# A change to a kernel

A Trainium2 kernel in raw Bass. Each change is traced through the code before it is run; then its result is given, and at the end why.

## The inputs

From the reference program:

~~~python
D_MODEL = 1024
BATCH = 1
SEQ = 128
DEPTH = 1
DEC_BATCH = 1
DEC_SEQ = 512
PAST_LEN = 128
F32 = jnp.float32
GRID_W = 64
D_MIX = 512
A_HEADS = 8
A_HD = 64
A_LORA_W = 64
A_LORA_A = 64
A_LORA_G = 128
B_HEADS = 8
B_HD = 64
WIN_R = 8
WIN_C = 16
C_GROUP = 16
C_GROUPS = D_MIX // C_GROUP
C_STATE = 64
N_EXPERTS = 64
TOP_K = 8
N_GROUPS = 8
TOPK_GROUPS = 4
D_EXPERT = 128
D_SHARED = 128
ROUTED_SCALE = 2.5
LN_EPS = 1e-5
GN_EPS = 64e-5
NEG = -1e30
Q_BLOCK = 128
DN_ALPHA = (2 * DEPTH) ** 0.25
DN_BETA = (8 * DEPTH) ** -0.25
A_COLS = 3 * D_MIX + 2 * A_LORA_W + 2 * A_LORA_A + A_LORA_G
IN_COLS = A_COLS + 3 * D_MIX + D_MIX + 3 * D_MODEL
kernel_name = 'hybrid_rwkv7_natten_s5_moe_diffusion_step'
~~~

The reference program's inputs, by name, type and shape:

~~~text
x_prompt: float32 [1, 128, 1024]
x_sample: float32 [1, 512, 1024]
c: float32 [1, 1024]
cache_na_k: float32 [1, 1, 8, 128, 64]
cache_na_v: float32 [1, 1, 8, 128, 64]
state_rwkv: float32 [1, 1, 2, 8, 64, 64]
state_s5_re: float32 [1, 1, 2, 32, 64]
state_s5_im: float32 [1, 1, 2, 32, 64]
c_ctx: float32 [1024]
w_ada: float32 [1, 1024, 6144]
b_ada: float32 [1, 6144]
w_in: float32 [1, 1024, 7040]
rwkv_mu: float32 [1, 1920]
rwkv_w0: float32 [1, 2, 512]
rwkv_w2: float32 [1, 2, 64, 512]
rwkv_a0: float32 [1, 2, 512]
rwkv_a2: float32 [1, 2, 64, 512]
rwkv_g2: float32 [1, 128, 512]
rwkv_kk: float32 [1, 512]
rwkv_ka: float32 [1, 512]
rwkv_rk: float32 [1, 512]
rwkv_gn_g: float32 [1, 512]
rwkv_gn_b: float32 [1, 512]
na_rpb: float32 [1, 8, 15, 31]
s5_a_re: float32 [1, 2, 32, 64]
s5_a_im: float32 [1, 2, 32, 64]
s5_log_dt: float32 [1, 2, 32]
s5_b_re: float32 [1, 32, 64, 16]
s5_b_im: float32 [1, 32, 64, 16]
s5_c_re: float32 [1, 32, 16, 64]
s5_c_im: float32 [1, 32, 16, 64]
s5_d: float32 [1, 512]
s5_w_glu: float32 [1, 512, 512]
s5_b_glu: float32 [1, 512]
w_branch: float32 [1, 3, 512, 1024]
w_out: float32 [1, 1024, 1024]
ln1_g: float32 [1, 1024]
ln1_b: float32 [1, 1024]
router_w: float32 [1, 1024, 64]
router_bias: float32 [1, 64]
exp_w_gate: float32 [1, 64, 1024, 128]
exp_w_up: float32 [1, 64, 1024, 128]
exp_w_down: float32 [1, 64, 128, 1024]
sh_w_gate: float32 [1, 1024, 128]
sh_w_up: float32 [1, 1024, 128]
sh_w_down: float32 [1, 128, 1024]
ln2_g: float32 [1, 1024]
ln2_b: float32 [1, 1024]
~~~

## The kernel

This version passes the check below. Parts that the changes do not touch are left out, as marked.

~~~python
import math
import itertools
from contextlib import ExitStack
import concourse.bass as bass
from concourse import mybir
from concourse.alu_op_type import AluOpType as ALU
F32 = mybir.dt.float32
F32R = mybir.dt.float32r
I32 = mybir.dt.int32
U32 = mybir.dt.uint32
ACT = mybir.ActivationFunctionType
AX = mybir.AxisListType
ds = bass.ds
P = 128
D = 1024
KT = D // P
TS, TP = 512, 128
N = TS + TP
NT = N // P
MIX = 512
MT = MIX // P
HEADS, HD = 8, 64
# ... lines 23 to 29 left out
ALPHA = 2.0 ** 0.25
LN_EPS, GN_EPS = 1e-5, 64e-5
E_N, E_F, TOPK = 64, 128, 8
EGROUPS, TOPG = 8, 4
# ... lines 34 to 42 left out
class Chain:
    def __init__(self, eng, sem, base=0):
        self.eng, self.sem, self.base, self.n = eng, sem, base, 0
    def __call__(self, ins):
        self.n += 1
        ins.then_inc(self.sem, 1)
        self.eng.wait_ge(self.sem, self.base + self.n)
# ... lines 50 to 53 left out
        last = mm(out[b], l[:, b], r, start=start, stop=stop)
    return last
def sems(nc, m, names):
    new = [nc.alloc_semaphore(name) for name in names.split()]
    m.phase_sems += new
    return new
# ... lines 60 to 97 left out
def s5_cmul(eng, link, out_re, out_im, xr, xi, yr, yi, t, negate_im=False):
# ... lines 99 to 111 left out
def front_phase(nc, m, a):
    with ExitStack() as ctx:
        def sb(name, shape, dt=F32):
            return ctx.enter_context(nc.sbuf_tensor(name, shape, dt))
        def pb(name, shape):
            return ctx.enter_context(nc.psum_tensor(name, shape, F32))
# ... lines 118 to 133 left out
        def s5b(name, shape):
            return s5c.enter_context(nc.sbuf_tensor(name, shape, F32))
# ... lines 136 to 144 left out
        rows = s5b("s5_rows", [P, P])
# ... lines 146 to 169 left out
        (m.s_c, m.s_x, m.s_b0, m.s_b1, m.s_w0, m.s_w1, m.s_w2, m.s_w3, m.s_a0, m.s_a1, m.s_ident, m.s_pcol_mm, m.s_pcol,
         m.s_silu, m.s_ada, m.s_mod, m.s_xt_mm, m.s_ht, m.s_z_mm, m.s_z_act, m.s_z_dve, m.s_ad_mm, m.s_z_out0,
         m.s_z_out1, m.s_pad, m.s_mu, m.s_nb, m.s_zs, m.s_sh, m.s_kp_mm, m.s_kp, m.s_kp_out, m.s_v_mm, m.s_v_sb, m.s_v_out0,
         m.s_v_out1, m.s_nv_out, m.s_cm, m.s_cm_mm, m.s_cmT, m.s_cm_out, m.s_late, m.s_part, m.s_adr, m.s_adt, m.s_cc, m.s_cc_mm, m.s_ht2) = sems(
# ... lines 174 to 176 left out
        (m.s_p5, m.s_p5c, m.s_d5, m.s_p5b, m.s_p5_mm, m.s_c5_mm, m.s_pc, m.s_csb, m.s_dt, m.s_sin, m.s_exps, m.s_dve5,
         m.s_pl5, m.s_bb, m.s_msk0, m.s_msk, m.s_vt, m.s_at, m.s_at_mm, m.s_at_sb, m.s_at_o0, m.s_at_o1, m.s_at_o2, m.s_at_o3, m.s_t_mm, m.s_tm,
         m.s_t_sb, m.s_vt_out, m.s_tt_out) = sems(
            nc, m, "s_p5 s_p5c s_d5 s_p5b s_p5_mm s_c5_mm s_pc s_csb s_dt s_sin s_exps s_dve5 s_pl5 s_bb s_msk0 s_msk s_vt "
            "s_at s_at_mm s_at_sb s_at_o0 s_at_o1 s_at_o2 s_at_o3 s_t_mm s_tm s_t_sb s_vt_out s_tt_out")
        (m.r_w, m.r_st, m.r_pool, m.r_blk, m.r_lev, m.r_st_mm, m.r_sm, m.r_act, m.r_kk, m.r_sq, m.r_n_mm, m.r_rt, m.r_dve,
         m.r_kkn, m.r_lora, m.r_mm, m.r_sg, m.r_bd, m.r_kd, m.r_v_mm, m.r_v_sb, m.r_v_o0, m.r_v_o1, m.r_o0, m.r_o1, m.r_o2,
         m.r_o3, m.r_bo0, m.r_bo1, m.r_spill, m.r_km) = sems(
# ... lines 185 to 216 left out
        with nc.Block() as block:
# ... lines 218 to 316 left out
            def _(pool):
# ... lines 318 to 323 left out
                for n, name in enumerate(("s5_a_re", "s5_a_im", "state_s5_re", "state_s5_im")):
                    pool.dma_start(rows[32 * n:32 * n + 32, :], a[name].rearrange("d (j e) p -> (d j) (e p)", e=2)).then_inc(m.s_p5, 16)
# ... lines 326 to 362 left out
                first, second = table(0), table(1)
# ... lines 364 to 382 left out
            def _(pe):
# ... lines 384 to 478 left out
                turn(px[1][:, 0:P], rows[:], m.ident[:]).then_inc(m.s_p5_mm, 1)
# ... lines 480 to 667 left out
            def _(dve):
# ... lines 669 to 754 left out
                first, second = table(0), table(1)
# ... lines 756 to 880 left out
def s5_scan(nc, m, a):
    NSL = 2 * NC
    with ExitStack() as ctx:
        def sb(name, shape):
            return ctx.enter_context(nc.sbuf_tensor(name, shape, F32))
# ... lines 886 to 890 left out
        (m.s_la0, m.s_la1, m.s_la2, m.s_la3, m.s_lt, m.s_u_mm, m.s_u_sb, m.s_zz_mm, m.s_zz_sb, m.s_x5, m.s_y5_mm, m.s_y5_sb, m.s_f5_mm, m.s_f5_sb,
         m.s_ge5, m.s_glu_mm, m.s_glu_sb, m.s_glu_w, m.s_out5, m.s_fin_mm, m.s_fin_sb, m.s_du5, m.s_yc5, m.s_ut_mm,
         m.s_ut_sb, m.s_wt_sb) = sems(
            nc, m, "s_la0 s_la1 s_la2 s_la3 s_lt s_u_mm s_u_sb s_zz_mm s_zz_sb s_x5 s_y5_mm s_y5_sb s_f5_mm s_f5_sb s_ge5 s_glu_mm s_glu_sb "
            "s_glu_w s_out5 s_fin_mm s_fin_sb s_du5 s_yc5 s_ut_mm s_ut_sb s_wt_sb")
        def pb(name, shape):
            return ctx.enter_context(nc.psum_tensor(name, shape, F32))
# ... lines 898 to 908 left out
        (m.g5_mm, m.g5_sg, m.g5_o0, m.g5_o1) = sems(nc, m, "g5_mm g5_sg g5_o0 g5_o1")
# ... lines 910 to 1025 left out
        with nc.Block() as block:
# ... lines 1027 to 1039 left out
            def _(pe):
# ... lines 1041 to 1076 left out
                for f in range(MT):
# ... lines 1078 to 1081 left out
                    for b, sl in ((0, slice(0, TS)), (1, slice(TS, N))):
                        for k in range(MT):
                            if f == 0 and b == 0:
                                pe.wait_ge(m.s_ge5, k + 1)
                            last = nc.tensor.matmul(ps_gate[f % 2][:, b, 0:sl.stop - sl.start], glu_w[:, k, f * P:(f + 1) * P], y_f[:, k, sl],
# ... lines 1087 to 1143 left out
def rwkv_phase(nc, m, a):
    with ExitStack() as ctx:
        def sb(name, shape):
            return ctx.enter_context(nc.sbuf_tensor(name, shape, F32))
# ... lines 1148 to 1151 left out
        m.f_w, m.f_gn = sems(nc, m, "f_w f_gn")
# ... lines 1153 to 1161 left out
def gate_lane(nc, m, a, ctx):
# ... lines 1163 to 1166 left out
    m.b_mm, m.b_sg, m.b_o0, m.b_o1 = sems(nc, m, "b_mm b_sg b_o0 b_o1")
# ... lines 1168 to 1211 left out
def attention_lane(nc, m, a, ctx):
    QT = TS // P
    SCALE = HD ** -0.5
    HSLOTS = 3 * NT
    def sb(name, shape):
        return ctx.enter_context(nc.sbuf_tensor(name, shape, F32))
# ... lines 1218 to 1230 left out
    (m.n_ck, m.n_cv, m.n_rpb, m.n_rp0, m.n_rp, m.n_rpw, m.n_rev, m.n_lo, m.n_msk, m.n_tlo, m.n_thi, m.n_in0, m.n_in1,
     m.n_ck_mm, m.n_ckT, m.n_sc, m.n_lk, m.n_st, m.n_ex, m.n_tr, m.n_pA, m.n_pD, m.n_pv, m.n_o, m.n_rc, m.n_yt, m.n_yz,
     m.n_w0, m.n_w1) = sems(
# ... lines 1234 to 1247 left out
    def sp_lane(sp):
# ... lines 1249 to 1271 left out
        for i in range(NT + 1):
            yield
            if i:
                sp.wait_ge(m.n_yz, i)
                t = slice((i - 1) * P, i * P)
# ... lines 1277 to 1279 left out
    def pool_lane(pool):
# ... lines 1281 to 1284 left out
        for h in heads():
            for o in range(HSLOTS):
                if h + 1 < HEADS and o == 6:
                    pool.wait_ge(m.n_rev, 16 * (h + 2))
                    lo = rev[:, :, WIN_C:GRID_W]
                    nc.gpsimd.affine_select(out=lo, in_=lo, compare_op=ALU.is_ge, fill=NEG, base=WIN_C // 2 + GRID_W - WIN_C - 1,
# ... lines 1291 to 1293 left out
                    nc.gpsimd.affine_select(out=hi, in_=hi, compare_op=ALU.is_ge, fill=NEG, base=WIN_C // 2 - GRID_W,
                                            pattern=[[0, NDR], [1, GRID_W - WIN_C]], channel_multiplier=1).then_inc(m.n_msk, 1)
                yield
    def weighted(n):
        h, i = n // NT, n % NT
        b, hc = h // 2 % 2, slice((h % 2) * HD, (h % 2 + 1) * HD)
# ... lines 1300 to 1306 left out
    def pe_lane(pe):
# ... lines 1308 to 1317 left out
        for h in range(HEADS):
            q, hr = h // 2, slice((h % 2) * HD, (h % 2 + 1) * HD)
# ... lines 1320 to 1358 left out
        V = nc.vector
# ... lines 1360 to 1401 left out
    def act_lane(act):
# ... lines 1403 to 1410 left out
        for h in range(HEADS):
            for i in range(NT):
# ... lines 1413 to 1418 left out
                sl = slice(0, TS + P) if i < QT else slice(TS, TS + P)
                A(p_sb[:, sl], s_sb[:, sl], ACT.Exp, bias=nmax[:], accum_out=rsum[:]).then_inc(m.n_ex, 1)
# ... lines 1421 to 1431 left out
def rwkv_units(nc, m, a):
# ... lines 1433 to 1435 left out
    with ExitStack() as ctx:
        def sb(name, shape):
            return ctx.enter_context(nc.sbuf_tensor(name, shape, F32))
# ... lines 1439 to 1453 left out
        mv = sb("rc_mv", [P, 4, HEADS])
# ... lines 1455 to 1458 left out
        (m.c_vt, m.c_sg, m.c_ab, m.c_in, m.c_one, m.c_cs, m.c_d, m.c_ex, m.c_stage, m.c_gr, m.c_L, m.c_gd, m.c_y1, m.c_xd, m.c_x1, m.c_lj, m.c_g,
         m.c_gsb, m.c_yg, m.c_xg, m.c_yup, m.c_xup, m.c_kb_mm, m.c_kb, m.c_bo_mm, m.c_bo, m.c_stz, m.c_sts, m.c_rh_mm,
         m.c_rh, m.c_u_mm, m.c_un, m.c_y_mm, m.c_y, m.c_s_mm, m.c_s, m.c_st, m.c_sum, m.c_mu, m.c_yc, m.c_sq, m.c_sqs,
         m.c_var, m.c_pow, m.c_nrm, m.c_gn) = sems(
# ... lines 1463 to 1473 left out
        half = [slice(e * HD, (e + 1) * HD) for e in range(2)]
# ... lines 1475 to 1478 left out
        with nc.Block() as block:
            @block.sync
            def _(sp):
                fill = Lane(t_sp(sp), g_sp(sp))
                def load(n):
                    t = slice(chunk(n) * P, (chunk(n) + 1) * P)
# ... lines 1485 to 1508 left out
            def _(pe):
# ... lines 1510 to 1512 left out
                for n in range(UNITS):
# ... lines 1514 to 1516 left out
                    rows, cols = coupling(d)
# ... lines 1518 to 1530 left out
                    for q in range(MT):
                        for e in range(2):
                            mm(bank[2 + e][rows, q, HD:P], a_[half[e], q, rows], b_[half[e], q, cols], start=True, stop=True)
                            for own in (cols, rows):
# ... lines 1535 to 1564 left out
                    for j in range(LJ):
                        for g in range(2):
# ... lines 1567 to 1574 left out
                            for q in range(MT):
                                if j == LJ - 1:
                                    last = mm(bank[g][rows, q, 0:HD], lc[rows, g, q, :], yi[rows, g, q, :], start=True, stop=True)
# ... lines 1578 to 1597 left out
                        for g in range(2):
# ... lines 1599 to 1608 left out
                            for q in range(MT):
                                if j == LJ - 1:
                                    yg = mm(bank[g][cols, q, 0:HD], xi[rows, g, q, :], gg[rows, g, q, :], start=True, stop=True)
# ... lines 1612 to 1633 left out
                    for e in range(2):
                        for q in range(MT):
                            last = mm(u_ps[rows, e, q, :], yx[:, e, q, :], rhs[:, e, q, :], start=True, stop=True)
# ... lines 1637 to 1656 left out
            def _(dve):
# ... lines 1658 to 1666 left out
                def centred(n):
                    dve.wait_ge(m.c_cs, n * 2 + 1)
                    V.tensor_tensor(dm[:], cs[:], cs[:, :, P // 2 - 1:P // 2].to_broadcast([P, MT, P]), ALU.subtract).then_inc(m.c_cs, 1)
                def shifted(n):
                    dve.wait_ge(m.c_cs, n * 2 + 2)
                    V.tensor_tensor(dp[:], dm[:], sig[:], ALU.subtract).then_inc(m.c_d, 1)
                def sums(n):
                    dve.wait_ge(m.c_y, n * 2 + 2)
                    V.tensor_reduce(mv[:, 0], ys[:], AX.X, ALU.add).then_inc(m.c_sum, 1)
                    dve.wait_ge(m.c_sum, n + 1)
                    V.tensor_scalar(mv[:, 1], mv[:, 0], 1.0 / HD, None, ALU.mult).then_inc(m.c_mu, 1)
                def squares(n):
                    dve.wait_ge(m.c_sq, n + 1)
                    V.tensor_reduce(mv[:, 2], yq[:], AX.X, ALU.add).then_inc(m.c_sqs, 1)
                    dve.wait_ge(m.c_sqs, n + 1)
                    V.tensor_scalar(mv[:, 3], mv[:, 2], 1.0 / HD, GN_EPS, ALU.mult, ALU.add).then_inc(m.c_var, 1)
# ... lines 1683 to 1692 left out
                for n in range(UNITS):
# ... lines 1694 to 1717 left out
                    for j in range(LJ):
                        if j < LJ - 1:
                            fill(FILL_MID)
                        for g in range(2):
                            c = n * (2 * LJ) + 2 * j + g
                            rows, cols = coupling(d)
                            if j == LJ - 1:
                                dve.wait_ge(m.c_yup, c - 1)
                                V.tensor_copy(yx[rows, g], yi[rows, g])
# ... lines 1727 to 1731 left out
                            else:
                                V.tensor_tensor(yi[:, g], yi[:, g], bank[g][:, :, 0:HD], ALU.subtract).then_inc(m.c_yup, 1)
                        for g in range(2 if j < LJ - 1 else 0):
                            dve.wait_ge(m.c_xg, n * (2 * LJ - 2) + 2 * j + g + 1)
                            V.tensor_tensor(xi[:, g], xi[:, g], bank[2 + g][:, :, 0:HD], ALU.subtract).then_inc(m.c_xup, 1)
# ... lines 1737 to 1759 left out
            def _(act):
# ... lines 1761 to 1782 left out
                for n in range(UNITS):
# ... lines 1784 to 1786 left out
                    rows, cols = coupling(n % 2)
                    act.wait_ge(m.c_gd, n * 7 + 1)
                    A(lc[rows], banks[rows, 2:4, :, HD:P], ACT.Identity).then_inc(m.c_L, 1)
# ... lines 1790 to 1797 left out
                    for j in range(LJ):
                        for g in range(2):
                            c = n * (2 * LJ) + 2 * j + g
                            act.wait_ge(m.c_g, c + 1)
                            b = rows if j == LJ - 1 else slice(0, P)
# ... lines 1803 to 1827 left out
            def _(pool):
# ... lines 1829 to 1843 left out
                def centre(n):
                    pool.wait_ge(m.c_mu, n + 1)
                    G.tensor_tensor(ys[:], ys[:], mv[:, 1].unsqueeze(2).to_broadcast([P, HEADS, HD]), ALU.subtract).then_inc(m.c_yc, 1)
                def scaled(n):
                    pool.wait_ge(m.c_var, n + 1)
                    G.tensor_tensor(mv[:, 3], mv[:, 3], m.neghalf[:], ALU.pow).then_inc(m.c_pow, 1)
                    pool.wait_ge(m.c_pow, n + 1)
                    G.tensor_tensor(ys[:], ys[:], mv[:, 3].unsqueeze(2).to_broadcast([P, HEADS, HD]), ALU.mult).then_inc(m.c_nrm, 1)
# ... lines 1852 to 1888 left out
def mm3(nc, out, w_hi, w_lo, x_hi, x_lo, first, last):
    nc.tensor.matmul(out, w_hi, x_hi, start=first, stop=False)
# ... lines 1891 to 1893 left out
def merge_buffers(nc, m, a, early):
    tail, out = [], []
    def sb(room, name, shape, dt=F32):
        room.append(4 * math.prod(shape[1:]) + 31 & ~31)
        return early.enter_context(nc.sbuf_tensor(name, shape, dt))
    m.gj = sb(tail, "gj", [P, NT, TOPK])
# ... lines 1900 to 1903 left out
    m.x1 = sb(tail, "x1", [P, NT, D])
    m.mT = sb(tail, "mT", [P, D // P, N])
    m.acc = sb(tail, "acc", [P, NT, D])
# ... lines 1907 to 1919 left out
    m.f_bv = part(m.acc, "p t d -> p (t d)", 0, NT * MIX).rearrange("p (t h v) -> p t h v", t=NT, h=HEADS)
    m.f_ya = part(m.x1, "p t d -> p (t d)", F_YA, MT * N).rearrange("p (k n) -> p k n", k=MT)
# ... lines 1922 to 1932 left out
def merge_phase(nc, m, a):
# ... lines 1934 to 1939 left out
    g2, gg_, gb = m.g2w, m.gng, m.gnb
    with ExitStack() as c2:
        def sb2(name, shape, dt=F32):
            return c2.enter_context(nc.sbuf_tensor(name, shape, dt))
# ... lines 1944 to 1948 left out
        (m.g_y2, m.g_yhi, m.g_ylo, m.g_whi, m.g_wlo, m.g_b_mm, m.g_pr, m.g_sum, m.o_w, m.o_x, m.o_g) = sems(
            nc, m, "g_y2 g_yhi g_ylo g_whi g_wlo g_b_mm g_pr g_sum o_w o_x o_g")
        (m.f_g_mm, m.f_bvd, m.f_y, m.f_t_mm, m.f_t, m.f_s_mm, m.f_s, m.f_out, m.f_dve) = sems(
# ... lines 1952 to 1955 left out
        with nc.Block() as block:
# ... lines 1957 to 1973 left out
            def _(pool):
                G = nc.gpsimd
                BONUS = {0: (0, 1), 1: (2, 3), 2: (4,)}
                for t in range(LAST):
# ... lines 1978 to 1980 left out
                    G.tensor_tensor(w_lo[:, t % 2], w[:, t % 4], w_hi[:, t % 2].bitcast(F32), ALU.subtract).then_inc(m.g_wlo, 1)
# ... lines 1982 to 1985 left out
            def _(pe):
                def gated(i):
                    if i >= 2:
                        pe.wait_ge(m.f_y, i - 1)
                    nc.tensor.matmul(ps_g[:, i % 2, :], m.lg[:, i * P:(i + 1) * P], g2[:], start=True, stop=True).then_inc(m.f_g_mm, 1)
# ... lines 1991 to 2006 left out
                for t in range(LAST):
# ... lines 2008 to 2013 left out
                    for o, sl in ((pb_0[:, b, 0:NH], slice(0, NH)), (pb_1[:, b, 0:NH], slice(NH, N))):
                        for k in range(MT):
                            if t == 0:
                                pe.wait_ge(m.g_ylo, k + 1)
                            last = mm3(nc, o, w_hi[:, b, k, :], w_lo[:, b, k, :], y_hi[:, y, k, sl], y_lo[:, y, k, sl],
# ... lines 2019 to 2025 left out
            def _(act):
# ... lines 2027 to 2065 left out
                act.dma_start(m.x1[:, 0:NT - 1], a["x_sample"].rearrange("(t p) d -> p t d", p=P)).then_inc(m.o_x, 16)
                act.dma_start(m.x1[:, NT - 1], a["x_prompt"]).then_inc(m.o_x, 16)
            @block.vector
            def _(dve):
                V = nc.vector
                link = Chain(dve, m.f_dve)
                def branch(b):
                    dve.wait_ge(m.g_yhi, MT + b)
                    V.tensor_tensor(y_lo[:, b % 2], y_in[1] if b == 1 else ya, y_hi[:, b % 2].bitcast(F32),
                                    ALU.subtract).then_inc(m.g_ylo, 1)
# ... lines 2076 to 2085 left out
                for k in range(MT):
                    dve.wait_ge(m.g_yhi, k + 1)
                    V.tensor_tensor(y_lo[:, 0, k], y_in[0][:, k], y_hi[:, 0, k].bitcast(F32), ALU.subtract).then_inc(m.g_ylo, 1)
# ... lines 2089 to 2108 left out
def norm_stats(V, dve, link, m, x, st, mv, sqv, sq, t):
    V.bn_stats(st[:, 0], x[:, 0:512])
    link(V.bn_stats(st[:, 1], x[:, 512:1024]))
    link(V.bn_aggr(mv[:, 0:2], st.rearrange("p s c -> p (s c)")))
    V.tensor_scalar_add(mv[:, 2:3], mv[:, 1:2], LN_EPS).then_inc(sqv, 1)
    dve.wait_ge(sq, t + 1)
    link(V.reciprocal(mv[:, 3:4], mv[:, 3:4]))
SLOTS = P
JOBS = (N * TOPK + E_N * (SLOTS - 1)) // SLOTS + 1
# ... lines 2118 to 2120 left out
def residual_router_phase(nc, m, a):
# ... lines 2122 to 2125 left out
    with ExitStack() as ctx:
        def sb(name, shape, dt=F32):
            return ctx.enter_context(nc.sbuf_tensor(name, shape, dt))
        wo, g1, s2, b2 = m.wo, m.g1, m.s2, m.b2
        lng, lnb = sb("mg_lng", [P, D]), sb("mg_lnb", [P, D])
        h2, tp = m.xg[:, 0:2], m.xg[:, 2:4]
        st, mv = sb("mg_st", [P, NT, 2, 6]), sb("mg_mv", [P, NT, 4])
# ... lines 2133 to 2140 left out
        before, ones = sb("ro_before", [P, P]), sb("ro_ones", [P, P])
        col_i, tok_i = sb("ro_coli", [P, P], I32), sb("ro_toki", [P, NT * TOPK + 1], I32)
        col, tok = sb("ro_col", [P, P]), sb("ro_tok", [P, NT * TOPK + 1])
        cnt, nb, end, start = (sb(x, [P, E_N]) for x in ("ro_cnt", "ro_nb", "ro_end", "ro_start"))
        pl, job, place = (sb(x, [P, NT, TOPK]) for x in ("ro_pl", "ro_job", "ro_place"))
        hot_p = wo[:].rearrange("p k c -> p (k c)")[:, 0:NT * TOPK * P].rearrange("p (q c) -> p q c", q=NT * TOPK)
        hot_j = mT[:].rearrange("p k n -> p (k n)")[:, 0:NT * TOPK * JCOLS].rearrange("p (q c) -> p q c", q=NT * TOPK)
# ... lines 2148 to 2152 left out
        ps = ctx.enter_context(nc.psum_tensor("ps_ro", [P, NT, E_N], F32))
# ... lines 2154 to 2156 left out
        halves = (slice(0, TS), slice(TS, N))
        (m.o_h2, m.o_hw0, m.o_hw1, m.o_mm, m.o_dve, m.o_sq, m.o_nrm, m.o_ln, m.o_t_mm, m.o_ht, m.o_tp, m.o_pl, m.o_sqv, m.o_lv,
         m.t_w, m.t_b, m.t_mm, m.t_sc, m.t_iota, m.t_const, m.t_dve, m.t_ch, m.t_cnt, m.t_hot, m.t_tid, m.t_je, m.t_row,
         m.u_w, m.u_wd, m.u_up, m.u_sg, m.u_hu, m.u_hh, m.u_dn, m.u_acc) = sems(
# ... lines 2161 to 2163 left out
        with nc.Block() as block:
            @block.sync
            def _(sp):
                sp.dma_start(lng[:], a["ln1_g"].partition_broadcast(P)).then_inc(m.o_lv, 16)
                sp.dma_start(lnb[:], a["ln1_b"].partition_broadcast(P)).then_inc(m.o_lv, 16)
# ... lines 2169 to 2179 left out
            def _(pool):
# ... lines 2181 to 2184 left out
                G.iota(col_i[:], pattern=[[1, P]], base=0, channel_multiplier=0)
                G.iota(tok_i[:, 0:NT * TOPK].rearrange("p (t j) -> p t j", t=NT), pattern=[[TOPK * P, NT], [1, TOPK]], base=1,
                       channel_multiplier=TOPK)
                G.iota(tok_i[:, NT * TOPK:], pattern=[[0, 1]], base=0, channel_multiplier=1).then_inc(m.t_iota, 1)
                pool.wait_ge(m.t_iota, 1)
                G.affine_select(out=low[:], in_=low[:], compare_op=ALU.is_ge, fill=0.0, base=-1,
                                pattern=[[1, EGROUPS], [-1, EGROUPS]], channel_multiplier=0)
                G.affine_select(out=before[:], in_=before[:], compare_op=ALU.is_ge, fill=0.0, base=-1,
# ... lines 2193 to 2196 left out
                for t in range(NT):
                    x = m.x1[:, t]
                    pool.wait_ge(m.o_nrm, t + 1)
                    G.tensor_tensor(x, x, lng[:], ALU.mult).then_inc(m.o_pl, 1)
                    pool.wait_ge(m.o_pl, t + 1)
                    G.tensor_tensor(x, x, lnb[:], ALU.add).then_inc(m.o_ln, 1)
                for c, sl in enumerate(halves):
                    pool.wait_ge(m.u_sg, c + 1)
                    pool.wait_ge(m.u_hu, c + 1)
                    G.tensor_tensor(hh[:, sl], sg[:, sl], hu[:, sl], ALU.mult).then_inc(m.u_hh, 1)
# ... lines 2207 to 2211 left out
            def _(pe):
# ... lines 2213 to 2230 left out
                def logits(t):
# ... lines 2232 to 2236 left out
                    for k in range(KT):
                        last = split_mm(mm, ps[:, t, :], m.h2T[:, k, t * P:(t + 1) * P], rw[:, k, :], k == 0, k == KT - 1)
# ... lines 2239 to 2288 left out
                def placed(t):
                    pe.wait_ge(m.t_hot, t + 1)
                    for j in range(TOPK):
                        q = t * TOPK + j
                        last = mm(ps_j[:, 0:JCOLS], hot_p[:, q, :], hot_j[:, q, :], start=(q == 0), stop=(q == NT * TOPK - 1))
# ... lines 2294 to 2301 left out
            def _(act):
                A = nc.scalar.activation
                def rooted(t):
                    act.wait_ge(m.o_sqv, t + 1)
                    A(mv[:, t, 3:4], mv[:, t, 2:3], ACT.Sqrt).then_inc(m.o_sq, 1)
# ... lines 2307 to 2311 left out
                def scored(t0, t1):
                    act.wait_ge(m.t_mm, t1)
                    A(sc[:, t0:t1], ps[:, t0:t1], ACT.Sigmoid).then_inc(m.t_sc, 1)
# ... lines 2315 to 2323 left out
                for c, sl in enumerate(halves):
                    act.wait_ge(m.u_up, c + 1)
                    A(sg[:, sl], pg[0, c], ACT.Silu).then_inc(m.u_sg, 1)
                    A(hu[:, sl], pg[1, c], ACT.Identity).then_inc(m.u_hu, 1)
                for t in range(NT):
                    for n in (2 * t, 2 * t + 1):
                        act.wait_ge(m.u_dn, n + 1)
                        A(m.acc[:, n // 2, ts512(n % 2)], ps_o[:, (n // 2 + 1) % 2, ts512(n % 2)], ACT.Identity).then_inc(m.u_acc, 1)
            @block.vector
            def _(dve):
                V = nc.vector
                link = Chain(dve, m.o_dve)
# ... lines 2336 to 2338 left out
                def residual(t):
                    x, c = m.x1[:, t], t // (NT - 1)
# ... lines 2341 to 2343 left out
                    link(V.scalar_tensor_tensor(x, x, ALPHA, tp[:, t % 2], ALU.mult, ALU.add))
                    norm_stats(V, dve, link, m, x, st[:, t], mv[:, t], m.o_sqv, m.o_sq, t)
                    V.tensor_scalar(x, x, mv[:, t, 0:1], mv[:, t, 3:4], ALU.subtract, ALU.mult).then_inc(m.o_nrm, 1)
                def modulate(t):
# ... lines 2348 to 2352 left out
                    link(V.tensor_tensor(h2[:, t % 2], m.x1[:, t], s2[:, c], ALU.mult))
                    V.tensor_tensor(h2[:, t % 2], h2[:, t % 2], b2[:, c], ALU.add).then_inc(m.o_h2, 1)
                def select(i):
                    t0, t1 = SELECT[i]
                    n, T = t1 - t0, slice(t0, t1)
# ... lines 2358 to 2367 left out
                    for t in range(t0, t1):
                        gj = grp[:, t].unsqueeze(1).to_broadcast([P, EGROUPS, EGROUPS])
                        gi = grp[:, t].unsqueeze(2).to_broadcast([P, EGROUPS, EGROUPS])
                        V.tensor_tensor(gt[:, t], gj, gi, ALU.is_gt)
                        last = V.tensor_tensor(eq[:, t], gj, gi, ALU.is_equal)
# ... lines 2373 to 2409 left out
                link(V.tensor_tensor(start[:], end[:], nb[:], ALU.subtract))
                link(V.tensor_scalar(start[:], start[:], float(SLOTS), 1.0, ALU.mult, ALU.add))
                link(V.tensor_scalar(cnt[:], end[:], tok[:, NT * TOPK:], None, ALU.is_le))
# ... lines 2413 to 2425 left out
                link(V.tensor_scalar(job[:], pl[:], ROUND, None, ALU.add))
                link(V.tensor_scalar(job[:], job[:], -ROUND, None, ALU.add))
                link(V.scalar_tensor_tensor(place[:], job[:], -float(SLOTS), top[:], ALU.mult, ALU.add))
                link(V.tensor_scalar(place[:], place[:], -1.0, None, ALU.add))
                dve.wait_ge(m.o_mm, NT)
                for t in range(NT):
                    Q = slice(t * TOPK, (t + 1) * TOPK)
                    V.tensor_tensor(hot_p[:, Q, :], col[:].unsqueeze(1).to_broadcast([P, TOPK, P]),
                                    place[:, t, :].unsqueeze(2).to_broadcast([P, TOPK, P]), ALU.is_equal)
                    for j in range(TOPK):
                        q = t * TOPK + j
                        last = V.tensor_scalar(hot_j[:, q, :], col[:, 0:JCOLS], job[:, t, j:j + 1], tok[:, q:q + 1], ALU.is_equal, ALU.mult)
                    last.then_inc(m.t_hot, 1)
                dve.wait_ge(m.t_row, 1)
                V.tensor_copy(m.jobs[:], ps_je[0:1, 0:P])
# ... lines 2441 to 2446 stand in the diff
            return ctx.enter_context(nc.sbuf_tensor(name, shape, dt))
        wg, wu = sb("me_wg", [P, JG, KT, E_F]), sb("me_wu", [P, JG, KT, E_F])
        wd = sb("me_wd", [P, JG, D])
        ids, outs = sb("me_ids", [P, JG], I32), sb("me_outs", [P, 2], I32)
        xg = m.xg
        xT = sb("me_xT", [P, 2, KT, P])
        sg, hh = sb("me_sg", [P, P]), sb("me_hh", [P, P])
        yb = sb("me_yb", [P, 2, D])
        scr = sb("me_scr", [P, 3])
        pick = sb("me_pick", [P, NT, TOPK, E_N])
        ps_x = ctx.enter_context(nc.psum_tensor("ps_jx", [P, 2, D], F32))
# ... lines 2458 to 2465 stand in the diff
        def run(eng, group, more=0):
            end = eng.value_load(m.last_group[0:1, 0:1], min_val=0, max_val=GROUPS - 1)
            for i in range(1 + more):
                group(i)
            with eng.Fori(1 + more, GROUPS + more) as i:
                with eng.If(i < end + (1 + more)):
                    group(i)
            return end
        with nc.Block() as block:
            @block.sync
            def _(sp):
                def group(i):
                    for s in range(JG):
                        n = i * JG + s
                        e = sp.value_load(m.jobs[0:1, ds(n, 1)], min_val=0, max_val=E_N - 1)
                        wait(sp, m.j_up, n - (JG - 1))
                        sp.dma_start(wg[:, s], gate_w[ds(e, 1)].rearrange("e p k f -> p (e k) f")).then_inc(w_land[s], 16)
                        sp.dma_start(wu[:, s], up_w[ds(e, 1)].rearrange("e p k f -> p (e k) f")).then_inc(w_land[s], 16)
                        wait(sp, m.j_dn, n - (JG - 1))
# ... lines 2485 to 2487 left out
            def _(pool):
# ... lines 2489 to 2491 left out
                def gather(s, n):
                    wait(pool, m.j_turn, n - (JG - 1))
                    absorb(0)
                    G.tensor_copy(ids[:, s:s + 1], m.tid[:, ds(n, 1)]).then_inc(m.j_ids, 1)
                    pool.wait_ge(m.j_ids, n + 1)
# ... lines 2497 to 2499 left out
                def scatter(i, s):
                    n, b = i * JG + s, s % 2
                    pool.wait_ge(m.j_y, n + 1)
                    wait(pool, y_out[b], i * 32 + s // 2 * 16)
                    absorb(0)
                    G.tensor_copy(outs[:, b:b + 1], m.row[:, ds(n, 1)]).then_inc(m.j_outs, 1)
                    pool.wait_ge(m.j_outs, n + 1)
                    absorb(1)
                    G.indirect_dma_start(m.yj_dram, bass.IndirectOffsetOnAxis(outs[:, b:b + 1], axis=0), yb[:, b], None,
                                         bounds_check=N * TOPK - 1, oob_is_err=False).then_inc(y_out[b], 16)
                def group(i):
                    for s in range(JG):
                        gather(s, i * JG + s)
                        if not (isinstance(i, int) and i == 0):
                            scatter(i - 1, s)
                G.memset(scr[:], 0.0).then_inc(m.j_scr, 1)
                pool.wait_ge(m.j_scr, 1)
# ... lines 2517 to 2522 left out
            def _(pe):
                mm = nc.tensor.matmul
                def turn(i, s, n):
                    pe.wait_ge(x_land[s], i * 16 + 16)
                    wait(pe, m.j_xt, n - 1)
                    for k in range(KT):
                        last = nc.tensor.transpose(ps_x[:, s % 2, k * P:(k + 1) * P], xg[:, s, k:D:KT], m.ident[:])
                    last.then_inc(m.j_turn, 1)
                def up(i, s, n):
                    pe.wait_ge(w_land[s], i * 32 + 32)
                    pe.wait_ge(m.j_xt, n + 1)
                    wait(pe, m.j_hh, n)
# ... lines 2535 to 2537 left out
                    last.then_inc(m.j_up, 1)
                def down(i, s, n):
                    pe.wait_ge(d_land[s], i * 16 + 16)
                    pe.wait_ge(m.j_hh, n + 1)
                    wait(pe, m.j_y, n)
                    for h in range(2):
                        last = mm(ps_d[:, ts512(h)], hh[:], wd[:, s, ts512(h)], start=True, stop=True)
                    last.then_inc(m.j_dn, 1)
                def group(i):
                    for s in range(JG):
# ... lines 2548 to 2552 left out
                        elif not (isinstance(i, int) and i == 0):
# ... lines 2554 to 2558 left out
            def _(act):
                def turned(s, n):
                    act.wait_ge(m.j_turn, n + 1)
                    wait(act, m.j_up, n - 1)
                    nc.scalar.activation(xT[:, s], ps_x[:, s].rearrange("p (k c) -> p k c", k=KT), ACT.Identity).then_inc(m.j_xt, 1)
                def silu(n):
                    act.wait_ge(m.j_up, n + 1)
                    wait(act, m.j_hh, n)
                    nc.scalar.activation(sg[:], ps_g[:, 0:P], ACT.Silu).then_inc(m.j_sg, 1)
# ... lines 2568 to 2573 left out
                for c in range(2):
                    act.dma_start(m.g2[:, c], m.mods_dram[c, GATE2 * D:(GATE2 + 1) * D].partition_broadcast(P)).then_inc(m.j_vec, 16)
                act.dma_start(m.ln2g[:], a["ln2_g"].partition_broadcast(P)).then_inc(m.j_vec, 16)
                act.dma_start(m.ln2b[:], a["ln2_b"].partition_broadcast(P)).then_inc(m.j_vec, 16)
                run(act, group)
                act.wait_ge(m.j_vec, 64)
            @block.vector
            def _(dve):
                V = nc.vector
                def mul(n):
                    dve.wait_ge(m.j_sg, n + 1)
                    wait(dve, m.j_dn, n)
                    V.tensor_tensor(hh[:], sg[:], ps_u[:, 0:P], ALU.mult).then_inc(m.j_hh, 1)
                def rows(i, s):
                    n, b = i * JG + s, s % 2
# ... lines 2589 to 2594 stand in the diff
                        if s:
# ... lines 2596 to 2601 stand in the diff
                                           m.top[:, t].unsqueeze(2).to_broadcast([P, TOPK, E_N]), ALU.is_equal)
                plink(last)
                for t in range(NT):
                    last = V.tensor_tensor(pick[:, t], pick[:, t], m.gates[:, t].unsqueeze(1).to_broadcast([P, TOPK, E_N]), ALU.mult)
                plink(last)
                V.tensor_reduce(m.gj[:], pick[:], AX.X, ALU.add)
                end = run(dve, group)
                rows(end, JG - 1)
def combine_phase(nc, m, a):
    with ExitStack() as ctx:
        def sb(name, shape, dt=F32):
            return ctx.enter_context(nc.sbuf_tensor(name, shape, dt))
        NR, HALF, BYPE = 8, TOPK // 2, 6
        own = sb("cb_rows", [P, NR - 3, HALF, D])
        diag = sb("cb_diag", [P, 3, BYPE, P])
        rows = [own[:, r] for r in range(NR - 3)] + [m.xg[:]]
        rows += [x[:].rearrange("p k n -> p (k n)")[:, 0:HALF * D].rearrange("p (j d) -> p j d", j=HALF) for x in (m.h2T, m.mT)]
        late = [x[:].rearrange("p k n -> p (k n)")[:, HALF * D:HALF * D + BYPE * P].rearrange("p (j c) -> p j c", j=BYPE) for x in (m.h2T, m.mT)]
        g2, lng, lnb = m.g2, m.ln2g, m.ln2b
        st = sb("cb_st", [P, NT, 2, 6])
# ... lines 2622 to 2629 stand in the diff
        def piece(t, j):
            return 2 * t + j // HALF
        with nc.Block() as block:
            @block.sync
            def _(sp):
                y_tok = m.yj_dram.rearrange("(t p j) d -> t p j d", p=P, j=TOPK)
                for q in range(2 * NT):
                    if q >= NR:
# ... lines 2638 to 2652 stand in the diff
                def weights(t):
                    nc.gpsimd.tensor_tensor(weight(t), m.ident[:].unsqueeze(1).to_broadcast([P, BYPE, P]),
# ... lines 2655 to 2677 stand in the diff
                            pe.wait_ge(m.e_first, 16)
                        elif j % HALF == (HALF // 2 if b == 0 else 0):
                            pe.wait_ge(m.e_land[b % NR], 16 * (b // NR + 1))
                        for h in range(2):
                            last = nc.tensor.matmul(ps[:, t % 2, ts512(h)], weight(t)[:, j, :], rows[b % NR][:, j % HALF, ts512(h)],
                                                    start=(j == 0), stop=(j == BYPE - 1))
                        if j == HALF - 1 or j == BYPE - 1:
                            last.then_inc(m.e_mm, 1)
            @block.scalar
            def _(act):
# ... lines 2688 to 2718 stand in the diff
    a["w_in_t"] = a["w_in"].rearrange("(k p) n -> p k n", p=P)
    m.mods_dram = nc.dram_tensor("mods_dram", [2, 6 * D], F32).ap()
    m.h2_dram = nc.dram_tensor("h2_dram", [N, D], F32).ap()
    m.yj_dram = nc.dram_tensor("yj_dram", [N * TOPK, D], F32).ap()
    m.u_dram = nc.dram_tensor("u_dram", [8, P, MT, N], F32).ap()
    m.g_dram = nc.dram_tensor("g_dram", [GT, P, N], F32).ap()
    m.z_dram = nc.dram_tensor("z_dram", [2 * MT, P, N], F32).ap()
    m.at_dram = nc.dram_tensor("at_dram", [2, 2, P, GP * P], F32).ap()
    m.vt_dram = nc.dram_tensor("vt_dram", [2, 2, P, GP * P], F32).ap()
    m.tt_dram = nc.dram_tensor("tt_dram", [P, G_N * P], F32).ap()
    m.vtok_dram = nc.dram_tensor("vtok_dram", [NT, P, MIX], F32).ap()
    m.lg_dram = nc.dram_tensor("lg_dram", [P, N], F32).ap()
    m.zv_dram = nc.dram_tensor("zv_dram", [NT, P, MIX], F32).ap()
    m.y_dram = nc.dram_tensor("y_dram", [3, P, MT, N], F32).ap()
    with ExitStack() as ctx:
        m.phase_sems = []
        def sb(stack, name, shape):
            return stack.enter_context(nc.sbuf_tensor(name, shape, F32))
# ... lines 2737 to 2763 left out
        with ExitStack() as tail:
# ... lines 2765 to 2771 left out
            m.g2 = sb(tail, "cb_g2", [P, 2, D])
# ... lines 2773 to 2789 left out
_OUTS = {"y_prompt": (TP, D), "y_sample": (TS, D), "new_k": (HEADS, TP, HD), "new_v": (HEADS, TP, HD),
         "new_rwkv": (2, HEADS, HD, HD), "new_s5_re": (2, 32, 64), "new_s5_im": (2, 32, 64)}
_RETURNED = {"y_prompt": (1, TP, D), "y_sample": (1, TS, D), "new_k": (1, 1, HEADS, TP, HD),
# ... lines 2793 to 2808 left out
~~~

## The check

Each version is built for the chip and then run in the instruction-level simulator with its race detector on. The run must end, and the outputs must be finite and agree with the reference within bounds. A version can fail by a data race, a semaphore race, a deadlock, NaN or inf, wrong values, a read of memory that it has not written, or a refusal by the build. The simulator fills memory that was never written with NaN and refuses most reads of bytes that still belong to an earlier tile.

## Change 1, to the kernel above

~~~diff
--- before.py
+++ after.py
@@ -2441,6 +2441,8 @@
                 dve.wait_ge(m.t_tid, 1)
                 link(V.tensor_scalar(m.row[:], ps_j[:, 0:JCOLS], -1.0, None, ALU.add))
                 V.tensor_single_scalar(m.tid[:], m.row[:], 3, ALU.arith_shift_right)
+BASE_SCALED = ((0, 1), (2, 3), (4,), ())
+BASE_SUMMED = ((), (0,), (1, 2), (3, 4))
 def moe_phase(nc, m, a):
     with ExitStack() as ctx:
         def sb(name, shape, dt=F32):
@@ -2458,8 +2460,8 @@
         ps_g, ps_u = (ctx.enter_context(nc.psum_tensor(x, [P, 512], F32)) for x in ("ps_jg", "ps_ju"))
         ps_d = ctx.enter_context(nc.psum_tensor("ps_jd", [P, D], F32))
         w_land, d_land, x_land = (sems(nc, m, " ".join(f"{x}{s}" for s in range(JG))) for x in ("j_w", "j_d", "j_x"))
-        (m.j_vec, m.j_ids, m.j_pick, m.j_outs, m.j_scr, m.j_turn, m.j_xt, m.j_up, m.j_sg, m.j_hh, m.j_dn, m.j_y, m.j_yw0, m.j_yw1) = sems(
-            nc, m, "j_vec j_ids j_pick j_outs j_scr j_turn j_xt j_up j_sg j_hh j_dn j_y j_yw0 j_yw1")
+        (m.j_vec, m.j_ids, m.j_pick, m.j_outs, m.j_scr, m.j_turn, m.j_xt, m.j_up, m.j_sg, m.j_hh, m.j_dn, m.j_y, m.j_yw0, m.j_yw1, m.j_base) = sems(
+            nc, m, "j_vec j_ids j_pick j_outs j_scr j_turn j_xt j_up j_sg j_hh j_dn j_y j_yw0 j_yw1 j_base")
         y_out = [m.j_yw0, m.j_yw1]
         gate_w = a["exp_w_gate"].rearrange("e (p k) f -> e p k f", p=P)
         up_w = a["exp_w_up"].rearrange("e (p k) f -> e p k f", p=P)
@@ -2589,6 +2591,18 @@
                     dve.wait_ge(m.j_dn, n + 1)
                     wait(dve, y_out[b], i * 32 + s // 2 * 16)
                     V.tensor_copy(yb[:, b], ps_d[:]).then_inc(m.j_y, 1)
+                blink = Chain(dve, m.j_base)
+                def base(s):
+                    if s == 0:
+                        dve.wait_ge(m.j_vec, 64)
+                    for t in BASE_SCALED[s]:
+                        last = V.tensor_tensor(m.acc[:, t], m.acc[:, t], m.g2[:, t // (NT - 1)], ALU.mult)
+                    if BASE_SCALED[s]:
+                        blink(last)
+                    for t in BASE_SUMMED[s]:
+                        last = V.scalar_tensor_tensor(m.acc[:, t], m.x1[:, t], ALPHA, m.acc[:, t], ALU.mult, ALU.add)
+                    if BASE_SUMMED[s]:
+                        blink(last)
                 def group(i):
                     for s in range(JG):
                         mul(i * JG + s)
@@ -2596,6 +2610,8 @@
                             rows(i, s - 1)
                         elif not (isinstance(i, int) and i == 0):
                             rows(i - 1, JG - 1)
+                        if isinstance(i, int) and i == 0:
+                            base(s)
                 plink = Chain(dve, m.j_pick)
                 for t in range(NT):
                     last = V.tensor_tensor(pick[:, t], m.slot[:, t].unsqueeze(1).to_broadcast([P, TOPK, E_N]),
@@ -2622,8 +2638,8 @@
         mv = sb("cb_mv", [P, NT, 4])
         ps = ctx.enter_context(nc.psum_tensor("ps_cb", [P, 2, D], F32))
         m.e_land = sems(nc, m, " ".join(f"e_land{r}" for r in range(NR)))
-        (m.e_used, m.e_dve, m.e_sqv, m.e_sq, m.e_nrm, m.e_pl, m.e_ln, m.e_out, m.e_dg, m.e_mm, m.e_sum, m.e_first, m.e_aff, m.e_outl) = sems(
-            nc, m, "e_used e_dve e_sqv e_sq e_nrm e_pl e_ln e_out e_dg e_mm e_sum e_first e_aff e_outl")
+        (m.e_used, m.e_dve, m.e_sqv, m.e_sq, m.e_ln, m.e_out, m.e_dg, m.e_mm, m.e_first, m.e_outl) = sems(
+            nc, m, "e_used e_dve e_sqv e_sq e_ln e_out e_dg e_mm e_first e_outl")
         left, right = slice(0, D // 2), slice(D // 2, D)
         def weight(t):
             return diag[:, t] if t < 3 else late[t - 3]
@@ -2638,15 +2654,15 @@
                         t, h = (q - NR) // 2, q % 2
                         sp.wait_ge(m.e_mm, 2 * t + h + 1)
                         if h:
-                            sp.wait_ge(m.e_used, (t + 1) * (TOPK - BYPE))
+                            sp.wait_ge(m.e_used, 2 * t + 2)
                     j0 = (q % 2) * HALF
                     if q == 0:
                         sp.dma_start(rows[0][:, 0:HALF // 2], y_tok[0, :, 0:HALF // 2, :]).then_inc(m.e_first, 16)
                         sp.dma_start(rows[0][:, HALF // 2:], y_tok[0, :, HALF // 2:HALF, :]).then_inc(m.e_land[0], 16)
                     else:
                         sp.dma_start(rows[q % NR], y_tok[q // 2, :, j0:j0 + HALF, :]).then_inc(m.e_land[q % NR], 16)
-                sp.wait_ge(m.e_aff, 2)
-                sp.dma_start(a["y_prompt"][:, left], m.acc[:, NT - 1, left]).then_inc(m.e_outl, 16)
+                sp.wait_ge(m.e_ln, NT + 1)
+                sp.dma_start(a["y_prompt"][:, right], m.acc[:, NT - 1, right]).then_inc(m.e_outl, 16)
                 sp.wait_ge(m.e_outl, 16)
             @block.gpsimd
             def _(pool):
@@ -2655,23 +2671,12 @@
                                             m.gj[:, t, 0:BYPE].unsqueeze(2).to_broadcast([P, BYPE, P]), ALU.mult).then_inc(m.e_dg, 1)
                 for t in range(NT):
                     weights(t)
-                for t in range(NT):
-                    sl = right if t == NT - 1 else slice(0, D)
-                    x = m.acc[:, t, sl]
-                    pool.wait_ge(m.e_nrm, t + 1)
-                    nc.gpsimd.tensor_tensor(x, x, lng[:, sl], ALU.mult).then_inc(m.e_pl, 1)
-                    pool.wait_ge(m.e_pl, t + 1)
-                    nc.gpsimd.tensor_tensor(x, x, lnb[:, sl], ALU.add).then_inc(m.e_ln, 1)
-                    pool.wait_ge(m.e_ln, t + 1)
-                    o = a["y_prompt"] if t == NT - 1 else a["y_sample"][t * P:(t + 1) * P, :]
-                    pool.dma_start(o[:, sl], x).then_inc(m.e_out, 16)
-                pool.wait_ge(m.e_out, 16 * NT)
             @block.tensor
             def _(pe):
                 for t in range(NT):
                     pe.wait_ge(m.e_dg, t + 1)
                     if t >= 2:
-                        pe.wait_ge(m.e_sum, t - 1)
+                        pe.wait_ge(m.e_used, 2 * t - 3)
                     for j in range(BYPE):
                         b = piece(t, j)
                         if b == 0 and j == 0:
@@ -2688,31 +2693,39 @@
                 for t in range(NT):
                     act.wait_ge(m.e_sqv, t + 1)
                     nc.scalar.activation(mv[:, t, 3:4], mv[:, t, 2:3], ACT.Sqrt).then_inc(m.e_sq, 1)
+                    act.wait_ge(m.e_ln, t + 1)
+                    sl = left if t == NT - 1 else slice(0, D)
+                    o = a["y_prompt"] if t == NT - 1 else a["y_sample"][t * P:(t + 1) * P, :]
+                    act.dma_start(o[:, sl], m.acc[:, t, sl]).then_inc(m.e_out, 16)
+                act.wait_ge(m.e_out, 16 * NT)
             @block.vector
             def _(dve):
                 V = nc.vector
                 link = Chain(dve, m.e_dve)
                 for t in range(NT):
                     x, c = m.acc[:, t], t // (NT - 1)
-                    for j in range(BYPE, TOPK):
-                        b, n = piece(t, j), t * (TOPK - BYPE) + j - BYPE
-                        dve.wait_ge(m.e_land[b % NR], 16 * (b // NR + 1))
-                        if j > BYPE:
-                            dve.wait_ge(m.e_used, n)
-                        V.scalar_tensor_tensor(x, rows[b % NR][:, j % HALF], m.gj[:, t, j:j + 1], x, ALU.mult, ALU.add).then_inc(m.e_used, 1)
-                    dve.wait_ge(m.e_used, (t + 1) * (TOPK - BYPE))
-                    dve.wait_ge(m.e_mm, 2 * t + 2)
-                    V.tensor_tensor(x, x, ps[:, t % 2], ALU.add).then_inc(m.e_sum, 1)
-                    dve.wait_ge(m.e_sum, t + 1)
-                    link(V.tensor_tensor(x, x, g2[:, c], ALU.mult))
-                    link(V.scalar_tensor_tensor(x, m.x1[:, t], ALPHA, x, ALU.mult, ALU.add))
+                    tmp = m.x1[:, t]
+                    first, second = (rows[piece(t, j) % NR][:, j % HALF] for j in range(BYPE, TOPK))
+                    b = piece(t, BYPE)
+                    if t < NT - 1:
+                        dve.wait_ge(m.e_mm, 2 * t + 2)
+                    dve.wait_ge(m.e_land[b % NR], 16 * (b // NR + 1))
+                    if t < NT - 1:
+                        V.scalar_tensor_tensor(tmp, first, m.gj[:, t, BYPE:BYPE + 1], ps[:, t % 2], ALU.mult, ALU.add).then_inc(m.e_used, 1)
+                    else:
+                        V.tensor_scalar(tmp, first, m.gj[:, t, BYPE:BYPE + 1], None, ALU.mult).then_inc(m.e_used, 1)
+                    dve.wait_ge(m.e_used, 2 * t + 1)
+                    V.scalar_tensor_tensor(tmp, second, m.gj[:, t, BYPE + 1:TOPK], tmp, ALU.mult, ALU.add).then_inc(m.e_used, 1)
+                    dve.wait_ge(m.e_used, 2 * t + 2)
+                    if t == NT - 1:
+                        dve.wait_ge(m.e_mm, 2 * t + 2)
+                        link(V.tensor_tensor(tmp, tmp, ps[:, t % 2], ALU.add))
+                    link(V.tensor_tensor(tmp, tmp, g2[:, c], ALU.mult))
+                    link(V.tensor_tensor(x, x, tmp, ALU.add))
                     norm_stats(V, dve, link, m, x, st[:, t], mv[:, t], m.e_sqv, m.e_sq, t)
-                    V.tensor_scalar(x, x, mv[:, t, 0:1], mv[:, t, 3:4], ALU.subtract, ALU.mult).then_inc(m.e_nrm, 1)
-                x = m.acc[:, NT - 1, left]
-                dve.wait_ge(m.e_nrm, NT)
-                V.tensor_tensor(x, x, lng[:, left], ALU.mult).then_inc(m.e_aff, 1)
-                dve.wait_ge(m.e_aff, 1)
-                V.tensor_tensor(x, x, lnb[:, left], ALU.add).then_inc(m.e_aff, 1)
+                    link(V.scalar_tensor_tensor(x, x, mv[:, t, 0:1], lng[:], ALU.subtract, ALU.mult))
+                    for sl in (left, right) if t == NT - 1 else (slice(0, D),):
+                        V.scalar_tensor_tensor(x[:, sl], x[:, sl], mv[:, t, 3:4], lnb[:, sl], ALU.mult, ALU.add).then_inc(m.e_ln, 1)
 STOP_AFTER = None
 def build(nc, a):
     m = Mem()
~~~

### Trace

1. Hunks in order.
 - Module level: `BASE_SCALED` and `BASE_SUMMED`, four tuples each, over token tiles 0..4.
 - `moe_phase` semaphores: `j_base` added.
 - Vector lane of `moe_phase`: `blink` and `base(s)`, on `m.acc`, `m.x1`, `m.g2`; `group` calls `base(s)` when `i` is the integer 0.
 - `combine_phase` semaphores: `e_nrm`, `e_pl`, `e_sum`, `e_aff` go.
 - sync: the `e_used` target is restated; the tail waits `e_ln` for `NT + 1` and stores the right half of `y_prompt`.
 - gpsimd: the affine and store loop goes.
 - tensor: the `e_sum` wait becomes `e_used, 2 * t - 3`.
 - scalar: stores join the Sqrt loop.
 - vector: sums go into `tmp = m.x1[:, t]`, then into `m.acc`; the affine is folded in.

2. Table lengths against JG. `base(s)` indexes four entries. `wait(dve, y_out[b], i * 32 + s // 2 * 16)` means two scatters of 16 per parity per group, so JG is 4. `rows` also takes `m.xg[:]` as one HALF = 4 slab. `s` runs 0..3, inside both tables.

3. How often does `base` run? In `run`, `for i in range(1 + more): group(i)` gives `group(0)` with a Python int; the Fori variable is a runtime value, already told apart by `isinstance(i, int)`. So one pass, s = 0..3. A second scaling of `acc` by g2 does not occur.

4. Order inside `base`, by hand.
 - s=0: acc[0], acc[1] times g2[0]; `blink` makes `j_base` 1 and waits 1.
 - s=1: tiles 2, 3 scaled, `j_base` 2; tile 0 summed, `j_base` 3.
 - s=2: tile 4 scaled by g2[4 // 4 = 1], `j_base` 4; tiles 1, 2 summed, `j_base` 5.
 - s=3: nothing scaled, so no `blink` on an unset `last`; tiles 3, 4 summed, `j_base` 6.
 Each tile is scaled once and summed once, with a wait between. Tile 0's scaling carries no increment, only tile 1's does; the Trainium skill's VectorE page says the next op does not start until the pipe empties, warns that this alone does not make a direct read-after-write safe, and says a semaphore or an intervening op does. Both stand here: tile 1's op, and the wait on it.

5. Who writes the operands of `base`? `m.g2` comes from two DMAs, `m.ln2g` and `m.ln2b` from one each, all on `j_vec`: 4 × 16 = 64. `if s == 0: dve.wait_ge(m.j_vec, 64)` waits the full total, so no partial count can satisfy it. The scalar engine issues them before `run(act, group)`, so no cycle arises with `mul(0)`. `m.acc` is filled by the `u_acc` activations and `m.x1` by the `o_ln` op, both in the block before. Printed lines of the expert block write neither: landings go to `wg`, `wu` and their like, scatters to `yj_dram`.

6. Is the algebra kept? Before: (acc + routed) × g2 + ALPHA × x1. Now acc holds acc × g2 + ALPHA × x1, and `link(V.tensor_tensor(x, x, tmp, ALU.add))` adds routed × g2. Equal up to fp32 rounding. The norm tail: (x − mean) × lng, then × `mv[:, t, 3:4]` + lnb, equals the old ((x − mean) × r) × lng + lnb.

7. Does `tmp` destroy a needed tile? `x1[t]` was last read by `base`, one block earlier; the old ALPHA × x1 read in combine is deleted. `rows` and `late` live in `own`, `xg`, `h2T`, `mT`, none of them `x1`.

8. `e_used` counts in combine: each tile adds two. t=0: first op 1, wait 1; second op 2, wait 2. t=2: 5, 6. t=4: 9, 10. Only VectorE raises it.
 Sync, q=8: t=0, h=0, `e_mm` 1, refills rows[0] after matmuls j=0..3. q=9: `e_mm` 2 and `e_used` 2, after matmuls j=4, 5 and both vector reads of rows[1]. Piece 9 then waits `e_land[1]` ≥ 32; the second DMA on that semaphore is issued only after the first was awaited at 16, so the two are never in flight together.

9. Can PE overwrite `ps` before it is read? t=2 waits `e_used` 1, the increment of the t=0 op that takes `ps[:, 0]` as its tensor operand. t=3 waits 3, the t=1 op. t=4 waits 5, the t=2 op. The second op of each tile reads `tmp`, not PSUM. For t=4 the PSUM add comes last, but no later matmul follows. In the other direction `dve.wait_ge(m.e_mm, 2 * t + 2)` stands before each read: 2, 4, 6, 8, and 10 for t=4. Each half of `ps` is 4 KiB, two whole banks, so reads of one half and writes of the other use different banks, which is what the PSUM page asks.

10. Could those waits form a cycle? t=0 and t=1 matmuls need no `e_used`. Vector t=0 needs `e_mm` 2; PE t=2 needs vector t=0's first op; sync's q=8, 9 need tile 0 only; PE t=4 needs piece 8 and vector t=2. Each arrow points back to an earlier tile.

11. Operand legality. `scalar_tensor_tensor(tmp, first, gj, ps, ...)` has one SBUF and one PSUM tensor, within the one-PSUM-input limit; gj is a [P, 1] scalar, and columns 6:7 and 7:8 cover j = 6, 7. Output is fp32 in SBUF. All start at partition 0, so the different-quadrant hang does not apply. `tensor_scalar` with `None` is an ordinary one-op form.

12. Dependent vector ops: both `e_used` ops are followed by their wait; g2, add and the mean op go through `link`; `norm_stats` ends with a linked reciprocal. For t=4 the left and right halves are disjoint columns, both after the linked mean op.

13. Stores and removed pool waits. `e_ln` gets one per tile for t=0..3, then 5 (left) and 6 (right). Scalar waits t + 1: 1..5, storing full tiles and then the left of `y_prompt`. Sync waits 6 and stores the right. Does Sqrt of t+1 stall behind a store wait? `e_ln` t + 1 is raised before vector reaches `e_sqv` t + 2, so it advances. Ends: `e_out` 80 from five DMAs, `e_outl` 16. The deleted `e_nrm`, `e_pl`, `e_sum`, `e_aff` have no printed user left in combine. A left store runs beside the right-half write; the columns differ.

14. Space: no buffer is added; one semaphore more in the expert phase, four fewer in combine.

15. Weighing: no step left an open fault. The riskiest new access is PE's reuse of `ps[:, t % 2]` under `e_used`, closed by `pe.wait_ge(m.e_used, 2 * t - 3)` landing on exactly the op that reads PSUM. Next is the early read of `m.g2`, closed by `dve.wait_ge(m.j_vec, 64)`. The forecast is a pass; the remaining doubt lies in the omitted expert-block lines.

Verdict before the run: it passes the check (chance of passing: 90 in 100).

### Result

The version passed the check. It also gave the right result on a Trainium2 chip.

## Why change 1 passed

A near version failed with a semaphore race:

~~~text
SemaphoreRace: DVE (I-17016) waits for semaphore $116 j_vec >= 32, which can be met by Activation (I-16904) (incremented it to 16), Activation (I-16905) (incremented it to 32) and also by Activation (I-16906) (incremented it to 48), Activation (I-16907) (incremented it to 64): on hardware the wait may pass after either.
~~~

From that version to this one:

~~~diff
--- before.py
+++ after.py
@@ -2595,5 +2595,5 @@
                 def base(s):
                     if s == 0:
-                        dve.wait_ge(m.j_vec, 32)
+                        dve.wait_ge(m.j_vec, 64)
                     for t in BASE_SCALED[s]:
                         last = V.tensor_tensor(m.acc[:, t], m.acc[:, t], m.g2[:, t // (NT - 1)], ALU.mult)
~~~

`base(0)` is a new early reader of `m.g2`: it scales `m.acc` inside the expert block, while the vector DMAs may still be landing. Four DMAs issued by the scalar engine raise `j_vec`: two for `m.g2`, one each for `m.ln2g` and `m.ln2b`, 16 apiece, 64 in all. The line that keeps it right is `dve.wait_ge(m.j_vec, 64)`: only the full total proves that both `g2` rows are in.

The near version waited for 32. The message names that wait and says it can be met by I-16904 and I-16905 and also by I-16906 and I-16907. Those are likely the two `g2` copies and the two norm vectors, in issue order; the message does not print their operands. The DMA page of the Trainium skill says that completion is not FIFO per issuing engine and that an intermediate value does not tell which bytes have landed. So 32 may come from increments of the `ln2g` and `ln2b` transfers while a `g2` row is still incomplete. The one changed line is 32 to 64.

The rule, from the message and that page: a wait on a semaphore shared by several DMAs must also count each DMA whose increments are ordered neither after the wait nor after the increments that it counts. The passing version's result on the chip was right; no run of the near version on a chip is shown.

The trace in hindsight. Step 5 decided it: it counted 4 × 16 = 64 on `j_vec` and said that no partial count can meet the wait, which is the fault of the near version. The result settles the remaining doubt over the omitted expert-block lines. The recount agrees: `j_base` reaches 6, `e_used` ends at 10, `e_ln` at 6, `e_out` at 80. Step 2 inferred JG = 4 from the scatter wait; its definition is left out, though the result bears it out. The closing words of step 10, that each arrow points back to an earlier tile, are too broad: VectorE waits on `e_mm` for the matmuls of its own tile. No cycle follows, since of VectorE's work those matmuls wait only for that on earlier tiles.

To carry over. When a change adds an earlier reader of data brought in by one of several DMAs that share a semaphore, check that its wait takes the total of all those whose increments are ordered neither after the wait nor after the ones it counts, not just the count up to the transfer it needs.
